# A change to a kernel

A Trainium2 kernel in raw Bass. Each change is traced through the code before it is run; then its result is given, and at the end why.

## The inputs

From the reference program:

~~~python
D_MODEL = 2048
BATCH = 1
SEQ = 256
DEPTH = 1
CHUNK = 64
HEAD_DIM = 128
N_HEADS_SB = 8
N_HEADS_CA = 8
W_SB = N_HEADS_SB * HEAD_DIM
W_CA = N_HEADS_CA * HEAD_DIM
LEFT_CHUNKS = 8
BAND = (LEFT_CHUNKS + 1) * CHUNK
REL_CLIP = 128
N_REL = REL_CLIP + CHUNK
Q_BLOCK = 128
D_FF = -(-8 * D_MODEL // (3 * 256)) * 256
D_PLE = 256
EPS = 1e-6
NEG = -1e30
IN_COLS = 3 * W_SB + 3 * W_CA + 2 * D_MODEL
DEPTH_2 = 2
N_MEM = 256
SC_WIDTH = 1024
SC_KERNEL = 3
SSD_HEADS = 32
SSD_HEAD_DIM = 64
SSD_WIDTH = SSD_HEADS * SSD_HEAD_DIM
SSD_STATE = 128
SSD_GROUPS = 4
SSD_CONV = 4
SSD_CHUNK = 128
SSD_CONV_DIM = SSD_WIDTH + 2 * SSD_GROUPS * SSD_STATE
DT_MIN = 0.001
DT_MAX = 0.1
MLA_HEADS = 16
MLA_Q_RANK = 768
MLA_KV_RANK = 512
MLA_NOPE = 128
MLA_ROPE = 64
MLA_V = 128
MLA_WIDTH = MLA_HEADS * MLA_V
ROPE_THETA = 10000.0
MEM_HEADS = 4
MEM_HEAD_DIM = 128
MEM_WIDTH = MEM_HEADS * MEM_HEAD_DIM
EVEN_IN = sum(EVEN_SPLITS)
EVEN_OUT = SC_WIDTH + SSD_WIDTH + MEM_WIDTH
def setup_inputs(seed=0):
    out = dict(first_inputs(seed))
    for name, value in second_inputs(seed + 1).items():
        if name != "x":
            out[name + "_2"] = value
    return out
def setup_inputs(seed=0):
    import zlib
    import numpy as np
    out = dict(_drawn_inputs(seed))
    spreads = {}
    factors = {'g_ple': 5.52,
     'mem_norm_w_2': 8.0,
     'ssd_conv_b_2': 6.653,
     'mem_k0_2': 3.869,
     'mem_v0_2': 3.078,
     'norm1_w_2': 6.241,
     'mla_q_norm_w_2': 8.0,
     'mla_kv_norm_w_2': 8.0,
     'mem_k1_2': 3.312}
    for name, (base, spread) in spreads.items():
        noise = np.random.default_rng([zlib.crc32(name.encode()), seed]).standard_normal(out[name].shape)
        drawn = base * np.exp(spread * noise) if base else spread * noise
        out[name] = __import__('jax').numpy.asarray(drawn.astype(out[name].dtype))
    for name, factor in factors.items():
        out[name] = (out[name] * factor).astype(out[name].dtype)
    return out
~~~

## The kernel

This version passes the check below. Parts that the changes do not touch are left out, as marked.

~~~python
from contextlib import ExitStack
import numpy as np
import concourse.bass as bass
from concourse import mybir
F32 = mybir.dt.float32
F32R = mybir.dt.float32r
I32 = mybir.dt.int32
ALU = mybir.AluOpType
ACT = mybir.ActivationFunctionType
AX = mybir.AxisListType
P = 128
TOK = 256
TH = TOK // P
D = 2048
NBW = 512
# ... lines 16 to 28 left out
OLW = 448
# ... lines 30 to 35 left out
GATED = 13
# ... lines 37 to 55 left out
SQ = 32
HEAD_AT_UNIT = (1, 3, 6, 9)
class At:
# ... lines 59 to 69 left out
    def landed(self):
# ... lines 71 to 77 left out
def program(nc, io, ctx):
    stream = io["stream"]
    base = (nc.sbuf_base + 63) // 64 * 64
    def place(name, shape, dt, at):
        return nc.alloc_sbuf_tensor_at(name, shape, dt, offset=base + at)
    def sem(name):
        return ctx.enter_context(nc.semaphore(name))
    def dram(name, shape):
        return nc.dram_tensor(name, shape, F32, kind="Internal").ap()
    K = 1024
# ... lines 88 to 90 left out
    AT, WD = 48 * K, 80 * K
    END = WD + 88 * K
# ... lines 93 to 106 left out
    ident = place("ident", [P, P], F32, END + 20 * K)
# ... lines 108 to 147 left out
    o_t = pair("o_t", 20, WD + 20 * K)
    def row_of(at, *items):
        out = []
        for name, shape, dt in items:
            out.append(place(name, shape, dt, at))
            at += (int(np.prod(shape[1:])) * 4 + 31) // 32 * 32
        return out
# ... lines 155 to 166 left out
    dec, u_in, cv, xs, xdt, xde, st = row_of(
        AT, ("dec", [P, TH, HG * P], F32), ("u_in", [P, TH, 768], F32), ("cv", [P, 6, TOK], F32),
        ("xs", [P, TH, NBW], F32), ("xdt", [P, TH, NBW], F32), ("xde", [P, NBW], F32), ("st", [P, NBW], F32))
    th = place("th", [P, 6 * TOK], F32, AT + 8 * K)
    zth = place("zth", [P, TH, NBW], F32, END + 16 * K)
    ac_t = place("ac_t", [64, P], F32, AT + 30 * K)
    mbuf = []
    for n, at in enumerate((AT, WD + 60 * K)):
        mbuf.append(row_of(at, *[(f"m{n}_{name}", shape, F32) for name, shape in (
# ... lines 176 to 183 stand in the diff
        WD + 73 * K, ("kr", [P, TH, 64], F32), ("cosn", [P, TH, 64], F32), ("sinn", [P, TH, 64], F32),
        ("ang", [P, TH, 64], F32), ("ang2", [P, TH, 64], F32), ("ang3", [P, TH, 64], F32),
        ("lz0", [P, H3], F32), ("lz1", [P, H3], F32), ("lp0", [P, H3], F32), ("lp1", [P, H3], F32),
# ... lines 187 to 189 left out
    kr_t = place("kr_t", [P, 2, TOK], F32, END + 16 * K)
    lqk, q_b, lrope0 = row_of(
        XT + 3 * K, ("lqk", [P, 2, 2, TOK], F32), ("q_b", [P, TOK // SQ, 2 * SQ], F32), ("lrope0", [P, TH, P], F32))
    k_b = place("k_b", [P, TOK // SQ, 2 * SQ], F32, WD + 86 * K)
    lv = [place(f"lv{n}", [P, TH, HD], F32, XT + at * K) for n, at in enumerate((14, 10, 11))]
    lrope = (lrope0, place("lrope1", [P, TH, P], F32, WD + 74 * K + 512))
    lr0, lr1, lsm, rswap = row_of(
        WD + 60 * K, ("lr0", [P, TOK], F32), ("lr1", [P, TOK], F32),
        ("lsm", [P, 16], F32), ("rswap", [P, TH, P], F32))
# ... lines 199 to 204 stand in the diff
    turn = [ctx.enter_context(nc.psum_tensor(f"turn{n}", [P, NBW], F32)) for n in range(2)]
    ps_s = ctx.enter_context(nc.psum_tensor("ps_s", [P, NBW], F32))
    ps_y = ctx.enter_context(nc.psum_tensor("ps_y", [P, NBW], F32))
    d_mem = dram("d_mem", (TOK, 4 * NBW))
    d_in = dram("d_in", (TOK, W_IN1))
    d_x = [dram(f"d_x{n}", (TOK, D)) for n in range(3)]
    d_h = dram("d_h", (TOK, NBW))
    d_e = dram("d_e", (8, 4 * P))
    d_skew = dram("d_skew", (P, 8, 4 * P))
    d_ev = dram("d_ev", (TOK, 10240))
    d_ac = dram("d_ac", (TH, 32 * P))
    d_x4 = dram("d_x4", (TOK, D))
# ... lines 217 to 219 left out
    def halves(a):
        return a.rearrange("(t p) n -> p t n", p=P)
# ... lines 222 to 229 left out
    H_MOVES = 16 + 4 * 16
    MEM_C = ((0, 1), (1, 2), (2, 4), (4, 6), (6, 8))
# ... lines 232 to 238 stand in the diff
    turn_hi = sem("turn_hi")
    turn_lo = sem("turn_lo")
# ... lines 241 to 278 left out
    s_ut, s_conv, s_th, s_silu, s_xt, s_cb = (sem(f"s_{n}") for n in ("ut", "conv", "th", "silu", "xt", "cb"))
    s_xs, s_cbm, s_xdt, s_xde, s_min = (sem(f"s_{n}") for n in ("xs", "cbm", "xdt", "xde", "min"))
    s_dec, s_st, s_state, s_m, s_xd, s_y = (sem(f"s_{n}") for n in ("dec", "st", "state", "m", "xd", "y"))
    s_ya, s_yb, s_zth, s_zs, s_yg, s_sq = (sem(f"s_{n}") for n in ("ya", "yb", "zth", "zs", "yg", "sq"))
    s_gm, s_gr, s_tile = (sem(f"s_{n}") for n in ("gm", "gr", "tile"))
    c_in, c_u, c_th, c_zs, c_w, c_ut, c_wt, c_conv, c_y, c_hi, c_lo = (
# ... lines 285 to 291 left out
    l_zs, l_tile = sem("l_zs"), sem("l_tile")
    fin_mul = sem("fin_mul")
    fin_ready, fin_act, fin_out = sem("fin_ready"), sem("fin_act"), sem("fin_out")
    TURN = {"mem": 0, "x": 4, "mix": 8, "ffn": 12, "ffo": 16, "ple": 27, "x3": 31,
            "sy": 35, "x4": 39, "oy": 43}
# ... lines 297 to 303 left out
    def regrouped(a, on=True):
        return a.rearrange("p (b c i) -> p c b i", b=4, i=SQ) if on else natural(a)
    def res_tile(stage, units, b, k, step):
        n, at = divmod(b * units + k - RES_AT[stage][step], units)
# ... lines 308 to 341 left out
    def _(pool):
        def load_tile(src, b, slot, value):
            for s_, v_ in value:
                pool.wait_ge(s_, v_)
            pool.dma_start(xin[slot][:, :, :], src[:, :, bass.ds(b.times(NBW), NBW)])\
                .then_inc(xin_landed[slot], 16)
        def store_tile(dst, b, slot, s_, v_):
            pool.wait_ge(s_, v_)
            pool.dma_start(dst[:, :, bass.ds(b.times(NBW), NBW)], tile[slot][:, :, :])\
                .then_inc(tile_moved[slot], 16)
        def all_stored(count):
            for s in range(2):
                pool.wait_ge(tile_moved[s], 16 * (count + 1))
        pool.dma_start(posi[:, :], io["positions"]).then_inc(tile_moved[0], 16)
        pool.memset(ident[:, :], 0.0).then_inc(zeroed, 1)
# ... lines 357 to 373 left out
        for at in (0, TOK):
# ... lines 375 to 384 left out
        for n in range(4):
# ... lines 386 to 388 left out
            if n == 3:
                pool.wait_ge(turn_lo, 2 * TURN["mem"] + 2 + 2)
# ... lines 391 to 398 left out
        pool.dma_start(pl_row[:, :, :], halves(io["p"])).then_inc(late_in, 16)
# ... lines 400 to 414 left out
        def load_head(j, J, m):
# ... lines 416 to 422 left out
            pool.dma_start(v_h[j][:, :, :], halves(src)).then_inc(at_loaded[j], 16)
# ... lines 424 to 455 left out
        def load_blocks(dst, src, n):
            pool.wait_ge(turned, 2 * n)
            for b in range(P // SQ):
                pool.dma_start(dst[b * SQ:(b + 1) * SQ, :, :],
                               src[:, b * P:(b + 1) * P].rearrange("(a j) n -> j a n", j=SQ)).then_inc(blocks_in, 16)
        for n in range(BY_DVE["out"]):
            pool.wait_ge(tile_ready, n + 3)
            pool.dma_start(halves(d_h), tile[0][:, :, :]).then_inc(blocks_in, 16)
            pool.wait_ge(blocks_in, OUT_MOVES * n + 16)
# ... lines 465 to 467 left out
        def residual(stage, old, new, ready, turns):
            for b in range(2):
                load_tile(halves(old), At(b), b, [])
            for b in range(4):
                s_, v_ = ready(b)
# ... lines 473 to 481 left out
        for n in range(11):
            pool.wait_ge(sums_out, B0["ffn"] + 2 * n + 1 + 3)
            pool.dma_start(halves(d_h), tile[0][:, :, :]).then_inc(cols_in, 16)
            pool.wait_ge(cols_in, H_MOVES * n + 64 + 16)
            pool.wait_ge(turned, 2 * (TURN["ffo"] + n))
            for b in range(P // SQ):
                pool.dma_start(h_b[b * SQ:(b + 1) * SQ, :, :],
                               d_h[:, b * P:(b + 1) * P].rearrange("(a j) n -> j a n", j=SQ)).then_inc(cols_in, 16)
# ... lines 490 to 499 left out
        ev_v = halves(d_ev)
        mem_heads = [d_mem[:, 1024 * n:1024 * (n + 1)].rearrange("(t p) (m h d) -> p m t h d", p=P, m=2, h=4)
                     for n in range(2)]
        def load_mem(n, h, J, src):
            buf, landed = mqkv[n][J % len(mqkv[n])], m_loaded[J % len(mqkv[n])]
            for m in range(2):
                q = src[:, m * NBW:(m + 1) * NBW].rearrange("(t p) (h d) -> p t h d", p=P, h=4)
                pool.dma_start(buf[:, 3 * m, :, :], q[:, :, bass.ds(h, 1), :].rearrange("p t h d -> p t (h d)"))\
                    .then_inc(landed, 16)
                kv = mem_heads[n][:, m, :, bass.ds(h, 1), :].rearrange("p t h d -> p t (h d)")
                pool.dma_start(buf[:, 1 + m, :, :], kv).then_inc(landed, 16)
# ... lines 511 to 529 left out
        def load_u(g):
            pool.dma_start(u_in[:, :, 0:512], ev_v[:, :, bass.ds(g.times(512, 1024), 512)]).then_inc(s_u, 16)
            for m in range(2):
                pool.dma_start(u_in[:, :, 512 + m * P:640 + m * P],
                               ev_v[:, :, bass.ds(g.times(P, 3072 + 512 * m), P)]).then_inc(s_u, 16)
# ... lines 535 to 537 left out
        def load_z(g):
            pool.dma_start(zt[:, :, :], ev_v[:, :, bass.ds(g.times(512, 4096), 512)]).then_inc(s_z, 16)
        load_ac(At(0))
        all_stored(STORED["l2"] + 5)
        load_u(At(0))
        load_z(At(0))
        for b in range(2):
# ... lines 545 to 553 stand in the diff
                pool.wait_ge(s_silu, g.times(1))
                load_u(g)
            store_block(ev_v, "sc", 2 * i, 0, At(12 + 2 * i), 0)
# ... lines 557 to 565 left out
            pool.wait_ge(s_gm, g.times(1))
            pool.tensor_tensor(g_r[:, :], g_ms[:, :], expo[:, :], ALU.pow).then_inc(s_gr, 1)
            store_block(ev_v, "sc", 2 * i + 1, 0, At(13 + 2 * i), 1)
# ... lines 569 to 576 stand in the diff
        pool.wait_ge(mask_ready, 5)
        for at in (0, TOK):
            pool.affine_select(out=causal[:, at:at + P], in_=causal[:, at:at + P], compare_op=ALU.is_ge, fill=NEG,
                               base=0, pattern=[[-1, P]], channel_multiplier=1).then_inc(mask_ready, 1)
        norm(6)
        om_v = halves(d_om)
# ... lines 583 to 620 left out
        for b in range(8):
# ... lines 622 to 625 left out
            if b == 0:
                for s in range(2):
                    pool.wait_ge(tile_moved[s], 16 * (STORED["ukv"] + 1))
                load_rope(0)
                load_q(0)
            if b == 2:
                for s in range(2):
                    pool.wait_ge(tile_moved[s], 16 * (STORED["ukv"] + 1 + 1))
# ... lines 634 to 639 left out
        for j in range(1, 8):
# ... lines 641 to 643 left out
            load_q(j)
            load_k(j)
            for J in (2 * j, 2 * j + 1):
# ... lines 647 to 652 stand in the diff
        for t in range(TH):
            pool.wait_ge(mean_ready, 8 + t)
            pool.tensor_tensor(rstd[:, 14 + t:15 + t], mean[:, 14 + t:15 + t], expo[:, 0:1], ALU.pow)\
                .then_inc(rstd_ready, 1)
    @block.tensor
    def _(pe):
        def unit(u, src, chunk, bank, first, last, width=NBW):
# ... lines 660 to 692 left out
        def turn_tile(n, src, ready, value):
            pe.wait_ge(ready, value)
            for h in range(2):
                pe.wait_ge(turn_lo, n.times(2, h + 1))
# ... lines 697 to 701 left out
                mm.then_inc(turned, 1)
        def source(turns, k):
            if k % 2 == 0:
                pe.wait_ge(turn_lo, 2 * (turns + k // 2) + 4)
# ... lines 706 to 709 left out
        pe.sem_inc(turned, 16)
# ... lines 711 to 713 left out
        for b in range(4):
            pe.wait_ge(sums_out, B0["mem"] + b + 1)
            for k in range(8):
                pe.wait_ge(turn_lo, 2 * TURN["mem"] + 2 + k + 1)
# ... lines 718 to 779 left out
        before = residual("mix", m_t, 8, TURN["mix"], TURN["ffn"], (sums_out, B0["mix"] + 3 + 3),
                          lambda: turn_tile(At(TURN["mix"] + 3), tile[0], tile_ready, 6))
# ... lines 782 to 792 left out
        before = residual("ffo", ff_t, 22, TURN["ffo"], TURN["ple"], (sums_out, B0["ffo"] + 3 + 3), None)
# ... lines 794 to 797 left out
        before = residual("gate", x_t, 8, TURN["ple"], TURN["x3"], (tile_ready, 4 + 3 + 3), before)
        def mem_job(n, J, p):
            _, qk_, pr_, pt_, y_, th_, sm_ = mbuf[n]
# ... lines 801 to 838 left out
        def pair_of(stage, b0, i, per, units, src, chunk, beside=None, turns=None, before=None):
# ... lines 840 to 865 left out
        def time_steps(p):
# ... lines 867 to 878 left out
            if p == 7:
                pe.wait_ge(dt_v, 5)
                nc.tensor.transpose(ps_s[0:64, 0:P], acum[:, :], ident[:, :]).then_inc(pe_once, 1)
        pair_of("ez", 0, 0, 0, 8, x3_t, 0, time_steps)
        def ssd(p, g):
# ... lines 884 to 907 left out
            if p == 9:
                pe.wait_ge(s_xde, n.times(1, 1))
                nc.tensor.matmul(ps_s[:, :], bm_t[:, :], xde[:, :], start=True, stop=True).then_inc(s_st, 1)
            if p == 11:
# ... lines 912 to 919 left out
                pe.wait_ge(turn_lo, 2 * (TURN["sy"] + g) + 2)
                nc.tensor.matmul(ps_y[:, :], cv[:, 5, P:TOK], st[:, :], start=True, stop=True).then_inc(s_y, 1)
        def turn_group(p, n):
            for h in range(2):
                if p == (3 if n < 3 else 1) + 3 * h:
                    pe.wait_ge(s_tile, n + 1)
                    pe.wait_ge(turn_lo, 2 * (TURN["sy"] + n) + h + 2)
                    for c in range(2):
                        for t in range(TH):
                            at = (2 * h + c) * P
                            mm = nc.tensor.transpose(ps_y[:, (c * TH + t) * P:(c * TH + t + 1) * P],
                                                     yb[:, t, at:at + P], ident[:, :])
                    mm.then_inc(turned, 1)
        def sc_beside(p, g):
            ssd(p, g)
            if g:
# ... lines 936 to 965 stand in the diff
            if q == 20:
                pe.wait_ge(c_lo, 2)
# ... lines 968 to 972 left out
        for b in range(3):
            n = B0["olow"] + b
            pe.wait_ge(sums_out, n + 1)
            for k in range(8):
                if (b, k) == (0, TURN_AT):
                    turn_x4(3)
                source(TURN["x4"], k)
# ... lines 980 to 1020 left out
        def latent_heads(p):
            if p == 0:
                mem_job(1, At(7), 7)
            for J in range(16):
# ... lines 1025 to 1042 left out
                if q == 3:
                    pe.wait_ge(l_exp, J + 1)
                    pe.wait_ge(l_qr, min((J + 1) // 2 + 1, 8))
                    for c in range(3):
                        mm = nc.tensor.transpose(turn[1][:, c * P:(c + 1) * P], lp[s][:, c * P:(c + 1) * P],
                                                 ident[:, :])
                    mm.then_inc(l_pt_ps, 1)
                if q == 4:
# ... lines 1051 to 1053 left out
                    v = lv[J % 3]
                    nc.tensor.matmul(ps_y[:, 0:P], lpt[s][:, 0:P], v[:, 0, :], start=True, stop=True)
                    nc.tensor.matmul(ps_y[:, P:TOK], lpt[s][:, P:TOK], v[:, 0, :],
# ... lines 1057 to 1063 stand in the diff
                        pe.wait_ge(turn_lo, 2 * (TURN["oy"] + n) + h + 2)
                        for c in range(2):
                            for t in range(TH):
                                at = n * NBW + (2 * h + c) * P
                                mm = nc.tensor.transpose(turn[0][:, (c * TH + t) * P:(c * TH + t + 1) * P],
                                                         ybuf[:, t, at:at + P], ident[:, :])
                        mm.then_inc(turned, 1)
# ... lines 1071 to 1077 left out
        for b in range(4):
            n = B0["oout"] + b
            pe.wait_ge(sums_out, n + 1)
            for k in range(10 if b < 3 else 10 - SPLIT_T):
                if b == 0:
                    latent_heads(32 + k)
                    if k >= 2:
                        pe.wait_ge(turn_lo, 2 * TURN["oy"] + k - 1 + 2)
# ... lines 1086 to 1088 left out
    def _(act):
        def split(u):
            act.wait_ge(raw_landed[u.slot], u.landed())
# ... lines 1092 to 1100 left out
        def high(n, dst, b, g=None):
            for h in range(2):
                act.wait_ge(turned, n.times(2, h + 1))
# ... lines 1104 to 1112 left out
        def high_blocks(n, src, dst, b, g=None):
            act.wait_ge(turned, 2 * (n + 1))
            if g is None:
                at = dst[0][:, 4 * b:4 * b + 4, :].rearrange("p c t -> p (c t)")
                last = nc.scalar.activation(at, src[:, :], ACT.Copy)
            else:
                for c in range(4):
                    last = nc.scalar.activation(dst[0][:, 4 * b + c, :], src[:, c * TOK:(c + 1) * TOK], ACT.Copy,
                                                scale=gain[:, g + 4 * b + c:g + 4 * b + c + 1])
            last.then_inc(turn_hi, 2)
        def square(src, col, b, count):
            if count is not None:
                act.wait_ge(squared, count)
# ... lines 1126 to 1187 left out
        def attend(p, i):
            for j in range(4):
# ... lines 1190 to 1206 left out
                if p == HEAD_AT_UNIT[j] + 6:
                    act.wait_ge(at_y_ps, J.times(1, 3))
                    head = At(j // 2 + 8 * s, i, 2)
                    nc.scalar.activation(y_t[0][:, bass.ds(head.times(1), 1), :].rearrange("p c t -> p (c t)"),
                                         ps_y[:, 0:TOK], ACT.Copy).then_inc(at_y_hi, 1)
# ... lines 1212 to 1230 left out
        def residual(stage, units, turns, dst, g, col, count, ready, before, gate=None):
# ... lines 1232 to 1235 left out
            def tile_out(b):
                act.wait_ge(*ready(b))
# ... lines 1238 to 1269 left out
        before = residual("mix", 8, TURN["ffn"], x_t, 32, 16, 8, from_sums("mix"),
                          at_turn(lambda: high(At(TURN["mix"] + 3), m_t, At(3))))
        def high_ffn(n, i):
            act.wait_ge(turned, At(TURN["ffo"] + n, i, 1).times(2, 2))
# ... lines 1274 to 1291 left out
        before = residual("ffo", 22, TURN["ple"], x_t, 48, 24, 12, from_sums("ffo"),
                          lambda k: high_ffn(10, 0) if k == 8 else None)
# ... lines 1294 to 1309 left out
        before = residual("gate", 8, TURN["x3"], x3_t, 64, 40, 16, lambda b: (tile_ready, 4 + b + 3),
                          before, ple_gate)
# ... lines 1312 to 1318 left out
        def mem_job(n, J, p, dst, chunk):
            _, qk_, pr_, pt_, y_, th_, sm_ = mbuf[n]
            qkv_ = mqkv[n][J.k % len(mqkv[n])]
            if p == 0:
                act.wait_ge(m_qk_ps, J.times(1, 1))
                nc.scalar.activation(qk_[:, :], turn[0][:, :], ACT.Copy).then_inc(m_qk, 1)
# ... lines 1325 to 1332 left out
            if p == 7:
                act.wait_ge(m_yt_ps, J.times(1, 1))
                nc.scalar.activation(dst[0][:, bass.ds(chunk, 1), :].rearrange("p c t -> p (c t)"),
                                     ps_y[:, TOK:2 * TOK], ACT.Copy, scale=0.5).then_inc(m_hi, 1)
# ... lines 1337 to 1381 left out
        def ssd(p, g):
# ... lines 1383 to 1406 left out
            if p == 9:
                act.wait_ge(s_st, n.times(1, 1))
                nc.scalar.activation(st[:, :], ps_s[:, :], ACT.Copy).then_inc(s_state, 1)
# ... lines 1410 to 1417 left out
        def high_group(p, n):
            for h in range(2):
                if p == (3 if n < 3 else 1) + 3 * h + 1:
                    act.wait_ge(turned, 2 * (TURN["sy"] + n) + h + 1)
# ... lines 1422 to 1434 left out
        def short(k, j):
            if k == 7 * j + 5:
                act.wait_ge(c_u, j + 1)
                nc.scalar.activation(sc_in[:, :, 2, :], sc_in[:, :, 3, :], ACT.Tanh, scale=0.5).then_inc(c_th, 1)
            if k == 7 * j + 11:
                act.wait_ge(c_y, j + 1)
                nc.scalar.activation(z_t[0][:, 20 + 4 * j:24 + 4 * j, :].rearrange("p c t -> p (c t)"),
                                     sc_y[:, :], ACT.Copy).then_inc(c_hi, 1)
# ... lines 1443 to 1486 left out
        def omem_beside(p):
# ... lines 1488 to 1494 left out
            if p == 14:
                act.wait_ge(pe_once, 7 - 2)
                nc.scalar.activation(kr_t[:, :, :].rearrange("p a t -> p (a t)"), ps_s[:, :], ACT.Copy).then_inc(act_once, 1)
# ... lines 1498 to 1517 left out
        def latent_heads(p):
            if p == 0:
                mem_job(1, At(7), 7, o_t, 19)
            for J in range(16):
                s, q = J % 2, p - 2 * J
                if q == 0:
                    if J % 2 == 0:
                        act.wait_ge(l_qr_ps, J // 2 + 1)
                        nc.scalar.activation(lr[J // 2 % 2][:, :], turn[1][:, 0:TOK], ACT.Copy).then_inc(l_qr, 1)
                if q == 1:
                    act.wait_ge(l_max, J + 1)
                    for x, w in enumerate((slice(0, P), slice(P, H3))):
                        last = nc.scalar.activation(lp[s][:, w], lz[s][:, w], ACT.Exp,
# ... lines 1531 to 1537 stand in the diff
                        w = slice(4 * n + 2 * h, 4 * n + 2 * h + 2)
                        nc.scalar.activation(o_t[0][:, w, :].rearrange("p c t -> p (c t)"), turn[0][:, :],
                                             ACT.Copy).then_inc(turn_hi, 1)
        act.wait_ge(cc, 4)
        for n in range(4):
# ... lines 1543 to 1548 left out
            if n >= 2:
                act.wait_ge(l_tile, n - 1)
# ... lines 1551 to 1562 left out
        for t in range(TH):
# ... lines 1564 to 1572 left out
            for b in range(2, 4):
                act.wait_ge(fin_act, 2 * t + b - 1)
                act.dma_start(halves(io["out"])[:, t, b * NBW:(b + 1) * NBW], res[:, b, t, :]).then_inc(act_moved, 16)
    @block.vector
    def _(dve):
# ... lines 1578 to 1589 left out
        def low(n, dst, b, g=None):
            for h in range(2):
                dve.wait_ge(turn_hi, n.times(2, h + 1))
                if g is None:
                    w = bass.ds(b.times(4, 2 * h), 2)
                    last = nc.vector.tensor_tensor(
                        dst[1][:, w, :].rearrange("p c t -> p (c t)"), turn[h][:, :],
                        dst[0][:, w, :].rearrange("p c t -> p (c t)").bitcast(F32), ALU.subtract)
                else:
                    for c in range(2):
                        w = bass.ds(b.times(4, 2 * h + c), 1)
                        last = nc.vector.scalar_tensor_tensor(
                            out=dst[1][:, w, :].rearrange("p c t -> p (c t)"),
                            in0=turn[h][:, c * TOK:(c + 1) * TOK],
                            scalar=gain[:, bass.ds(b.times(4, 2 * h + c + g), 1)],
# ... lines 1605 to 1612 stand in the diff
        def low_blocks(n, src, dst, b, g=None):
            dve.wait_ge(turn_hi, 2 * (n + 1))
            if g is None:
                w = slice(4 * b, 4 * b + 4)
                last = nc.vector.tensor_tensor(dst[1][:, w, :].rearrange("p c t -> p (c t)"), src[:, :],
                                               dst[0][:, w, :].rearrange("p c t -> p (c t)").bitcast(F32),
                                               ALU.subtract)
            else:
                for c in range(4):
                    last = nc.vector.scalar_tensor_tensor(
                        out=dst[1][:, 4 * b + c, :], in0=src[:, c * TOK:(c + 1) * TOK],
                        scalar=gain[:, g + 4 * b + c:g + 4 * b + c + 1],
                        in1=dst[0][:, 4 * b + c, :].bitcast(F32), op0=ALU.mult, op1=ALU.subtract)
            last.then_inc(turn_lo, 2)
        def mean_squares(r, col, count):
            dve.wait_ge(squared, count)
# ... lines 1629 to 1639 left out
        dve.sem_inc(turn_lo, 2)
# ... lines 1641 to 1652 left out
        def low_cols(dst, src, chunk, g, n):
# ... lines 1654 to 1658 left out
            last.then_inc(turn_lo, 1)
# ... lines 1660 to 1687 left out
        def attend(p, i):
            for j in range(4):
# ... lines 1690 to 1732 left out
                if p == HEAD_AT_UNIT[j] + 5:
                    dve.wait_ge(at_pt_ps, J.times(1, 1))
                    nc.vector.tensor_copy(p_t[s][:, :], turn[1][:, 0:H3]).then_inc(at_pt, 1)
# ... lines 1736 to 1749 left out
        for n in range(4):
# ... lines 1751 to 1765 left out
            dve.wait_ge(turned, 2 * (TURN["mix"] + n))
# ... lines 1767 to 1774 left out
        def residual(stage, units, turns, dst, g, add, before, norm_of=None):
# ... lines 1776 to 1813 left out
        before = residual("mix", 8, TURN["ffn"], x_t, 32, add_to("mix", 8),
                          at_turn(lambda: low(At(TURN["mix"] + 3), m_t, At(3))))
# ... lines 1816 to 1835 left out
        def next_ffn(p, n, i):
            if p == 6:
                dve.wait_ge(cols_in, At(n, i, 1).times(H_MOVES, 64 + H_MOVES))
                nc.vector.transpose(h_t[:, :].rearrange("p (c a i) -> p c a i", c=4, i=SQ),
                                    h_b[:, :, :].rearrange("p a (c i) -> p c a i", c=4)).then_inc(turned, 2)
            if p == 9:
                dve.wait_ge(turn_hi, At(TURN["ffo"] + n, i, 1).times(2, 2))
                w = bass.ds(At(n, i, 1).times(4), 4)
                nc.vector.tensor_tensor(ff_t[1][:, w, :].rearrange("p c t -> p (c t)"), h_t[:, :],
                                        ff_t[0][:, w, :].rearrange("p c t -> p (c t)").bitcast(F32),
                                        ALU.subtract).then_inc(turn_lo, 2)
# ... lines 1847 to 1850 left out
        before = residual("ffo", 22, TURN["ple"], x_t, 48, add_to("ffo", 22), lambda k: next_ffn(k, 10, 0))
# ... lines 1852 to 1873 left out
        before = residual("gate", 8, TURN["x3"], x3_t, 64, ple_add, before, (3, 24, 16))
        def mem_job(n, J, p, dst, chunk):
            _, qk_, pr_, pt_, y_, th_, sm_ = mbuf[n]
# ... lines 1877 to 1889 left out
            if p == 4:
                dve.wait_ge(m_pt_ps, J.times(1, 1))
                nc.vector.tensor_copy(pt_[:, :], turn[1][:, :]).then_inc(m_pt, 1)
# ... lines 1893 to 1931 left out
        def time_steps(p):
            if p == 0:
                summed(At(U0["dt"]))
                nc.vector.tensor_copy(dt_t[:, :], ps_y[0:32, 0:TOK]).then_inc(dt_v, 1)
# ... lines 1936 to 1954 left out
            if p == 5:
                dve.wait_ge(pe_once, 3)
                nc.vector.tensor_copy(acum[:, :], ps_y[:, 64:128]).then_inc(dt_v, 1)
# ... lines 1958 to 1960 left out
            if p == 7:
                dve.wait_ge(pe_once, 4)
                nc.vector.tensor_copy(ac_t[:, :], ps_s[0:64, 0:P]).then_inc(dt_v, 1)
# ... lines 1964 to 1968 left out
        def ssd(p, g):
            n = At(g)
            if p in (0, 1, 2):
                back = p + 1
# ... lines 1973 to 2050 left out
        def low_group(p, n):
            for h in range(2):
                if p == (3 if n < 3 else 1) + 3 * h + 1:
                    dve.wait_ge(turn_hi, 2 * (TURN["sy"] + n) + h + 1)
                    for c in range(2):
                        ch = 4 * n + 2 * h + c
                        last = nc.vector.scalar_tensor_tensor(
                            out=z_t[1][:, ch, :], in0=ps_y[:, c * TOK:(c + 1) * TOK], scalar=gain[:, 96 + ch:97 + ch],
                            in1=z_t[0][:, ch, :].bitcast(F32), op0=ALU.mult, op1=ALU.subtract)
                    last.then_inc(turn_lo, 1)
        def sc_beside(p, g):
            ssd(p, g)
            if g:
                low_group(p, g - 1)
        for g in range(4):
# ... lines 2066 to 2072 stand in the diff
                dve.wait_ge(c_th, j + 1)
                nc.vector.scalar_tensor_tensor(out=sc_in[:, :, 3, :], in0=sc_in[:, :, 2, :], scalar=1.0,
                                               in1=sc_in[:, :, 3, :], op0=ALU.add, op1=ALU.mult)\
                    .then_inc(c_zs, 1)
                dve.wait_ge(c_zs, j + 1)
# ... lines 2078 to 2091 stand in the diff
                        else:
                            last = nc.vector.scalar_tensor_tensor(
# ... lines 2094 to 2106 stand in the diff
                nc.vector.tensor_tensor(z_t[1][:, w, :].rearrange("p c t -> p (c t)"), sc_y[:, :],
                                        z_t[0][:, w, :].rearrange("p c t -> p (c t)").bitcast(F32),
                                        ALU.subtract).then_inc(c_lo, 1)
# ... lines 2110 to 2237 left out
        def latent_heads(p):
            if p == 0:
                mem_job(1, At(7), 7, o_t, 19)
            for J in range(16):
                s, q = J % 2, p - 2 * J
                sums = lsm[:, 8 * s:8 * s + 8]
                if q == 1:
                    dve.wait_ge(l_scores, J + 1)
                    nc.vector.scalar_tensor_tensor(out=lz[s][:, :], in0=ps_s[:, 0:H3], scalar=L_SCALE,
                                                   in1=causal[:, :], op0=ALU.mult, op1=ALU.add).then_inc(l_z, 1)
                    dve.wait_ge(l_z, J + 2)
                    for x, w in enumerate((slice(0, P), slice(P, H3))):
                        last = nc.vector.tensor_reduce(sums[:, x:x + 1], lz[s][:, w], AX.X, ALU.max, negate=True)
                    last.then_inc(l_max, 1)
                if q == 2:
                    dve.wait_ge(l_exp, J + 1)
                    nc.vector.reciprocal(sums[:, 4:6], sums[:, 2:4]).then_inc(l_inv, 1)
                if q == 3:
                    dve.wait_ge(l_pt_ps, J + 1)
                    nc.vector.tensor_copy(lpt[s][:, :], turn[1][:, 0:H3]).then_inc(l_pt, 1)
                if q == 4:
# ... lines 2259 to 2267 stand in the diff
                turn_pair((p + 1) // 4)
            for n in range(4):
                if p == GATED + 8 * n - 2:
                    dve.wait_ge(l_y, 4 * n + 5)
                    dve.wait_ge(l_zs, n + 1)
# ... lines 2273 to 2280 stand in the diff
                                                o_t[0][:, w, :].rearrange("p c t -> p (c t)").bitcast(F32),
                                                ALU.subtract).then_inc(turn_lo, 1)
# ... lines 2283 to 2329 left out
def tiles_of(w, width=NBW):
    k, n = w.shape
    w = w.reshape(k // (UCH * P), UCH, P, n // width, width).transpose(3, 0, 2, 1, 4)
    return w.reshape(-1, P, UCH * width)
def pairs_of(w):
    return w.reshape(len(w), 8, 2, P // SQ, SQ).transpose(0, 1, 3, 2, 4).reshape(len(w), -1)
def regroup(w):
    return w.reshape(len(w), -1, 4, 4, SQ).transpose(0, 1, 3, 2, 4).reshape(len(w), -1)
def kernel(**inputs):
    import numpy as np
    import concourse.bacc as bacc
    from concourse.bass_utils import run_bass_kernel_spmd as run
    a = {k: np.asarray(v) for k, v in inputs.items()}
    mem = np.concatenate([a[n] for n in ("mem_k0_2", "mem_v0_2", "mem_k1_2", "mem_v1_2")], axis=1)
    ffn = a["w_ffn_in"][0].reshape(D, 2, 11, 4, 4, SQ).transpose(0, 2, 1, 4, 3, 5).reshape(D, -1)
    sb, ca = (tiles_of(a[n][0]).reshape(4, 4, P, UW) for n in ("w_sb_out", "w_ca_out"))
# ... lines 2346 to 2353 stand in the diff
    first = [14 * b + k for b, k in EOUT_ORDER]
    w1 = a["w_in1_2"]
    uq = a["mla_w_uq_2"].reshape(768, 16, 192)
    uq = np.concatenate([pairs_of(uq[:, :, :P]), uq[:, :, P:].reshape(768, -1)], axis=1)
    ukv = a["mla_w_ukv_2"].reshape(512, 16, 2, P)
    ukv = np.stack([pairs_of(ukv[:, :, 0]).reshape(512, 4, NBW), ukv[:, :, 1].reshape(512, 4, NBW)], axis=2)
    out1 = np.concatenate([a["w_out1_2"][D:], a["w_out1_2"][:D]])
    win = a["w_in"][0]
    qkv = win[:, :6144].reshape(D, 2, 3, 8, 4, SQ)
    qk = qkv[:, :, :2].transpose(0, 1, 3, 4, 2, 5).reshape(D, 2, -1)
    win = np.concatenate([np.concatenate([qk, qkv[:, :, 2].reshape(D, 2, -1)], axis=2).reshape(D, -1), win[:, 6144:]],
                         axis=1)
    units = [tiles_of(mem), tiles_of(win),
             np.stack([sb, ca], axis=1).reshape(-1, P, UW),
             tiles_of(a["w_mix_out"][0]), tiles_of(ffn), tiles_of(a["w_ffn_out"][0]),
# ... lines 2369 to 2375 stand in the diff
        "mla_q_norm_w_2", "mla_kv_norm_w_2")])
    arrays = {
        "stream": stream, "gain_cols": gains.T, "x": a["x"][0], "mem": a["mem_2"][0], "p": a["p"][0, 0],
        "mem_cols": a["mem_2"][0].T.reshape(16, P, TOK).transpose(1, 0, 2),
        "x_cols": a["x"][0].T.reshape(16, P, TOK).transpose(1, 0, 2),
        "rel_bias": a["rel_bias"][0], "g_final": a["g_final"], "final_norm": a["final_norm_w_2"],
        "conv_cols": np.concatenate([a[n].reshape(-1, P) for n in (
            "sc_conv_w_2", "ssd_conv_w_2", "ssd_conv_b_2")]).T,
        "rowb": np.concatenate([a[n] for n in ("ssd_dt_bias_2", "ssd_a_log_2", "ssd_d_2")]),
        "inv": (10000.0 ** (-np.arange(32) / 32)).astype(np.float32), "positions": a["positions_2"].reshape(TH, P).T,
    }
    arrays = {k: np.ascontiguousarray(v) for k, v in arrays.items()}
# ... lines 2388 to 2394 left out
~~~

## The check

Each version is built for the chip and then run in the instruction-level simulator with its race detector on. The run must end, and the outputs must be finite and agree with the reference within bounds. A version can fail by a data race, a semaphore race, a deadlock, NaN or inf, wrong values, a read of memory that it has not written, or a refusal by the build. The simulator fills memory that was never written with NaN and refuses most reads of bytes that still belong to an earlier tile.

## Change 1, to the kernel above

~~~diff
--- before.py
+++ after.py
@@ -176,8 +176,9 @@
             ("qkv", [P, 4, TH, HD]), ("qk_t", [P, 2 * TOK]), ("prob", [P, 2 * TOK]), ("p_t", [P, 2 * TOK]),
             ("y", [P, TH, HD]), ("th", [P, TH, HD]), ("sm", [P, 8]))]))
     mqkv = [[mbuf[0][0]], [mbuf[1][0], place("m1_qkv_b", [P, 4, TH, HD], F32, XT + 10 * K)]]
-    sc_in, sc_cv, sc_y = row_of(AT, ("sc_in", [P, TH, 4, NBW], F32), ("sc_cv", [P, 4, TOK], F32),
-                                ("sc_y", [P, 4 * TOK], F32))
+    sc_in, sc_cv, sc_y, sc_u, sc_w = row_of(
+        AT, ("sc_in", [P, TOK // SQ, 4, P], F32), ("sc_cv", [P, 4, TOK], F32), ("sc_y", [P, 4 * TOK], F32),
+        ("sc_u", [P, 4, TOK], F32), ("sc_w", [P, 4, TOK], F32))
     lat, = row_of(WD + 20 * K, ("lat", [P, TH, 1344], F32))
     ybuf, = row_of(WD, ("ybuf", [P, TH, D], F32))
     (kr, cosn, sinn, ang, ang2, ang3, lz0, lz1, lp0, lp1, lpt0, lpt1) = row_of(
@@ -199,6 +200,8 @@
     lr = (lr0, lr1)
     causal = place("causal", [P, H3], F32, END + 21 * K)
     lat_junk = place("lat_junk", [P, 2560], F32, XT + 3 * K)
+    o_b = place("o_b", [P, TOK // SQ, P], F32, END + 8 * K)
+    o_r = place("o_r", [P, 4 * TOK], F32, END + 12 * K)
     zgt = place("zgt", [P, TH, NBW], F32, WD + 64 * K)
     res, fin = row_of(WD + 60 * K, ("res", [P, 4, TH, NBW], F32), ("fin", [P, D], F32))
     acc = [ctx.enter_context(nc.psum_tensor(f"acc{n}", [P, NBW], F32)) for n in range(4)]
@@ -232,7 +235,7 @@
     mem_in = [sem(f"mem_in{n}") for n in range(3)]
     cols_in = sem("cols_in")
     act_moved = sem("act_moved")
-    blocks_in = sem("blocks_in")
+    blocks_in, heads_in = sem("blocks_in"), sem("heads_in")
     OUT_MOVES, RES_MOVES = 16 + 4 * 16, 4 * 16
     BLOCKS = {"out": 0, "mix": 0, "ffo": 3, "gate": 7, "eout": 10}
     turned = sem("turned")
@@ -545,9 +548,10 @@
             store_block(ev_v, "ez", b, 0, At(10 + b), b)
         all_stored(STORED["l2"] + 6)
         def load_short(j):
-            for t in range(TH):
-                pool.dma_start(sc_in[:, t, :, :].rearrange("p a n -> p (a n)"),
-                               ev_v[:, t, 6144 + 2048 * j:6144 + 2048 * (j + 1)]).then_inc(c_in, 16)
+            for b in range(P // SQ):
+                w = 6144 + 2048 * j + NBW * b
+                pool.dma_start(sc_in[b * SQ:(b + 1) * SQ, :, :, :].rearrange("p a k n -> p a (k n)"),
+                               d_ev[:, w:w + NBW].rearrange("(a j) n -> j a n", j=SQ)).then_inc(c_in, 16)
         def sc_pair(i, last):
             g = At(1 + i)
             if not last:
@@ -569,8 +573,8 @@
         for n in range(4):
             sc_pair(n, n == 3)
         all_stored(STORED["eout"])
-        pool.wait_ge(c_ut, 2)
-        pool.wait_ge(c_wt, 2)
+        pool.wait_ge(c_ut, 1)
+        pool.wait_ge(c_wt, 1)
         load_short(1)
         residual("eout", d_x[2], d_x4, lambda b: (sums_out, B0["eout"] + b + 3), "x4")
         pool.memset(causal[:, :], 0.0).then_inc(mask_ready, 1)
@@ -647,6 +651,7 @@
                 load_v(J)
         pool.wait_ge(l_tile, 4)
         pool.dma_start(fin[:, :], io["final_norm"].partition_broadcast(P)).then_inc(late_in, 16)
+        pool.wait_ge(turn_lo, 2 * (TURN["oy"] + 3) + 2)
         for b in range(4):
             free = [] if b < 2 else [(sums_out, B0["oout"] + b + 1)]
             load_tile(halves(d_x4), At(b), b % 2, free)
@@ -936,30 +941,12 @@
                 turn_group(p, g - 1)
         for g in range(4):
             pair_of("sc", 2 * g, 0, 0, 8, x3_t, 0, lambda p: sc_beside(p, g))
-        def short(p, j):
-            if p == 8 + 7 * j:
-                if j:
-                    pe.wait_ge(c_y, j)
-                else:
-                    pe.wait_ge(turn_lo, 2 * TURN["x4"] + 2)
-                pe.wait_ge(c_u, j + 1)
-                pe.wait_ge(c_w, j + 1)
-                for src, banks, s_ in ((sc_in[:, :, 1, :], turn, c_ut), (sc_in[:, :, 0, :], (ps_s, ps_y), c_wt)):
-                    for h in range(2):
-                        for c in range(2):
-                            for t in range(TH):
-                                mm = nc.tensor.transpose(
-                                    banks[h][:, (c * TH + t) * P:(c * TH + t + 1) * P],
-                                    src[:, t, (2 * h + c) * P:(2 * h + c + 1) * P], ident[:, :])
-                        mm.then_inc(s_, 1)
         def turn_x4(b):
             turn_tile(At(TURN["x4"] + b), tile[b % 2], sums_out, B0["eout"] + b + 3)
         for q, (b, k) in enumerate(EOUT_ORDER):
             if k == 0:
                 pe.wait_ge(sums_out, B0["eout"] + b + 1)
             turn_group(q, 3)
-            for j in range(2):
-                short(q, j)
             if q == 6:
                 pe.wait_ge(turn_lo, 2 * TURN["x4"] + 2)
                 pe.wait_ge(m_lo, 5)
@@ -1057,7 +1044,7 @@
                                      start=True, stop=False)
                     nc.tensor.matmul(ps_y[:, P:TOK], lpt[s][:, TOK:H3], v[:, 1, :],
                                      start=False, stop=True).then_inc(l_y_ps, 1)
-            for n in range(4):
+            for n in range(3, 4):
                 for h in range(2):
                     if p == GATED + 8 * n + 2 * h:
                         pe.wait_ge(l_tile, n + 1)
@@ -1531,7 +1518,20 @@
                                                     bias=lsm[:, 8 * s + x:8 * s + x + 1],
                                                     accum_out=lsm[:, 8 * s + 2 + x:8 * s + 3 + x])
                     last.then_inc(l_exp, 1)
-            for n in range(4):
+            for n in range(3):
+                if p == GATED + 8 * n - 1:
+                    act.wait_ge(l_tile, n + 1)
+                    act.dma_start(halves(d_h), ybuf[:, :, n * NBW:(n + 1) * NBW]).then_inc(heads_in, 16)
+                if p == GATED + 8 * n + 1:
+                    act.wait_ge(heads_in, OUT_MOVES * n + 16)
+                    if n:
+                        act.wait_ge(turned, 2 * (TURN["oy"] + n))
+                    for b in range(P // SQ):
+                        act.dma_start(o_b[b * SQ:(b + 1) * SQ, :, :],
+                                      d_h[:, b * P:(b + 1) * P].rearrange("(a j) n -> j a n", j=SQ)).then_inc(heads_in, 16)
+                if p == GATED + 8 * n + 5:
+                    high_blocks(TURN["oy"] + n, o_r, o_t, n)
+            for n in range(3, 4):
                 for h in range(2):
                     if p == GATED + 8 * n + 2 * h:
                         act.wait_ge(turned, 2 * (TURN["oy"] + n) + h + 1)
@@ -1605,8 +1605,8 @@
                             in1=dst[0][:, w, :].rearrange("p c t -> p (c t)").bitcast(F32),
                             op0=ALU.mult, op1=ALU.subtract)
                 last.then_inc(turn_lo, 1)
-        def turn_blocks(n, count, src, dst):
-            dve.wait_ge(blocks_in, count)
+        def turn_blocks(n, count, src, dst, landed=blocks_in):
+            dve.wait_ge(landed, count)
             dve.wait_ge(turn_lo, 2 * n + 2)
             nc.vector.transpose(dst[:, :].rearrange("p (c a i) -> p c a i", c=4, i=SQ),
                                 src[:, :, :].rearrange("p a (c i) -> p c a i", c=4)).then_inc(turned, 2)
@@ -2066,7 +2066,7 @@
             splits("sc", 16, 16 * g, 0, 0, lambda k: sc_beside(k, g))
         def short(k, j):
             if k == 7 * j + 4:
-                dve.wait_ge(c_in, 32 * (j + 1))
+                dve.wait_ge(c_in, 64 * (j + 1))
                 nc.vector.tensor_tensor(sc_in[:, :, 1, :], sc_in[:, :, 1, :], sc_in[:, :, 2, :], ALU.mult)\
                     .then_inc(c_u, 1)
             if k == 7 * j + 6:
@@ -2078,14 +2078,20 @@
                 nc.vector.scalar_tensor_tensor(out=sc_in[:, :, 0, :], in0=sc_in[:, :, 3, :], scalar=0.5,
                                                in1=sc_in[:, :, 0, :], op0=ALU.mult, op1=ALU.mult)\
                     .then_inc(c_w, 1)
+            for at, src, dst, ready, done in ((6, 1, sc_u, c_u, c_ut), (7, 0, sc_w, c_w, c_wt)):
+                if k == 7 * j + at:
+                    dve.wait_ge(ready, j + 1)
+                    dve.wait_ge(c_y, j)
+                    nc.vector.transpose(dst[:, :, :].rearrange("p c (a i) -> p c a i", i=SQ),
+                                        sc_in[:, :, src, :].rearrange("p a (c i) -> p c a i", i=SQ)).then_inc(done, 1)
             if k == 7 * j + 8:
-                dve.wait_ge(c_ut, 2 * j + 2)
+                dve.wait_ge(c_ut, j + 1)
                 for tap in (2, 1, 0):
                     back = 2 - tap
                     if back:
                         dve.wait_ge(c_conv, 3 * j + back)
                     for c in range(4):
-                        u = turn[c // 2][:, c % 2 * TOK:c % 2 * TOK + TOK - back]
+                        u = sc_u[:, c, 0:TOK - back]
                         w = col2[:, 8 * tap + 4 * j + c:8 * tap + 4 * j + c + 1]
                         if back == 0:
                             last = nc.vector.tensor_scalar(sc_cv[:, c, :], u, w, None, ALU.mult)
@@ -2094,13 +2100,11 @@
                                 out=sc_cv[:, c, back:], in0=u, scalar=w, in1=sc_cv[:, c, back:],
                                 op0=ALU.mult, op1=ALU.add)
                     last.then_inc(c_conv, 1)
-                dve.wait_ge(c_wt, 2 * j + 2)
+            if k == 7 * j + 9:
+                dve.wait_ge(c_wt, j + 1)
                 dve.wait_ge(c_conv, 3 * j + 3)
-                for h in range(2):
-                    last = nc.vector.tensor_tensor(
-                        sc_y[:, 2 * h * TOK:2 * (h + 1) * TOK], (ps_s, ps_y)[h][:, :],
-                        sc_cv[:, 2 * h:2 * h + 2, :].rearrange("p c t -> p (c t)"), ALU.mult)
-                last.then_inc(c_y, 1)
+                nc.vector.tensor_tensor(sc_y[:, :], sc_w[:, :, :].rearrange("p c t -> p (c t)"),
+                                        sc_cv[:, :, :].rearrange("p c t -> p (c t)"), ALU.mult).then_inc(c_y, 1)
             if k == 7 * j + 11:
                 dve.wait_ge(c_hi, j + 1)
                 w = slice(20 + 4 * j, 24 + 4 * j)
@@ -2259,9 +2263,11 @@
                     dve.wait_ge(l_y_ps, J + 3)
                     dve.wait_ge(l_inv, J + 1)
                     for t in range(TH):
-                        last = nc.vector.tensor_scalar(ybuf[:, t, J * P:(J + 1) * P],
-                                                       ps_y[:, t * P:(t + 1) * P], sums[:, 4 + t:5 + t], None,
-                                                       ALU.mult)
+                        y_ = ybuf[:, t, J // 4 * NBW:(J // 4 + 1) * NBW].rearrange("p (b c i) -> p b c i", b=4, i=SQ)
+                        y_ = y_[:, :, J % 4, :] if J < 12 else ybuf[:, t, J * P:(J + 1) * P]
+                        z_ = ps_y[:, t * P:(t + 1) * P]
+                        last = nc.vector.tensor_scalar(y_, z_.rearrange("p (b i) -> p b i", i=SQ) if J < 12 else z_,
+                                                       sums[:, 4 + t:5 + t], None, ALU.mult)
                     last.then_inc(l_y, 1)
             if p % 4 == 3 and (p + 1) // 4 < 8:
                 rotate((p + 1) // 4)
@@ -2273,8 +2279,12 @@
                     y_ = ybuf[:, :, n * NBW:(n + 1) * NBW]
                     nc.vector.scalar_tensor_tensor(out=y_, in0=tile[n % 2][:, :, :], scalar=0.5, in1=y_,
                                                    op0=ALU.mult, op1=ALU.mult).then_inc(l_tile, 1)
+                if n < 3 and p == GATED + 8 * n + 4:
+                    turn_blocks(TURN["oy"] + n, OUT_MOVES * (n + 1), o_b, o_r, heads_in)
+                if n < 3 and p == GATED + 8 * n + 7:
+                    low_blocks(TURN["oy"] + n, o_r, o_t, n)
                 for h in range(2):
-                    if p == GATED + 8 * n + 2 * h:
+                    if n == 3 and p == GATED + 8 * n + 2 * h:
                         dve.wait_ge(turn_hi, 2 * (TURN["oy"] + n) + h + 1)
                         w = slice(4 * n + 2 * h, 4 * n + 2 * h + 2)
                         nc.vector.tensor_tensor(o_t[1][:, w, :].rearrange("p c t -> p (c t)"), turn[0][:, :],
@@ -2346,8 +2356,7 @@
     w0 = a["w_in0_2"]
     ein = np.concatenate([w0[:, 9248:EVW], w0[:, 6144:9216], w0[:, 4096:6144]], axis=1)
     dt = w0[:, 9216:9248].reshape(16, P, 32).transpose(1, 0, 2).reshape(1, P, -1)
-    short = np.concatenate([w0[:, 1024 * m + NBW * j:1024 * m + NBW * (j + 1)]
-                            for j in range(2) for m in range(4)], axis=1)
+    short = w0[:, :4096].reshape(D, 4, 2, 4, 4, SQ).transpose(0, 2, 4, 1, 3, 5).reshape(D, -1)
     out0 = np.concatenate([a["w_out0_2"][1024:], a["w_out0_2"][:1024]])
     split = BY_DVE["eout"] * NBW
     out0 = tiles_of(np.concatenate([regroup(out0[:, :split]), out0[:, split:]], axis=1))
@@ -2369,7 +2378,7 @@
              tiles_of(a["w_ple_in"][0]), tiles_of(a["w_ple_gate"][0]),
              tiles_of(ein[:, :10 * NBW]), dt, tiles_of(ein[:, 10 * NBW:]), tiles_of(short), out0[first], out0[28:],
              tiles_of(w1[:, :3 * OLW], OLW), tiles_of(w1[:, 3392:]), tiles_of(uq),
-             tiles_of(ukv.reshape(512, -1)), tiles_of(w1[:, 3 * OLW:3392]), tiles_of(out1)]
+             tiles_of(ukv.reshape(512, -1)), tiles_of(np.concatenate([regroup(w1[:, 3 * OLW:2880]), w1[:, 2880:3392]], axis=1)), tiles_of(out1)]
     stream = np.concatenate([np.pad(u, ((0, 0), (0, 0), (0, UW - u.shape[2]))) for u in units])
     gains = np.concatenate([a[n].reshape(-1, P) for n in (
         "mem_norm_w_2", "g_mix", "g_ffn", "g_ple", "norm0_w_2", "norm1_w_2", "ssd_norm_w_2",
~~~

### Trace

1. The hunks in order.
- `sc_in` becomes [P, 8, 4, 128]; `sc_u` and `sc_w` are added behind `sc_y` at AT.
- `o_b` and `o_r` are placed at END+8K and END+12K.
- Semaphore `heads_in` is new.
- `load_short` issues four block DMAs instead of two, and its guards change to 1.
- Pool waits on `turn_lo` before the last `xin` loads.
- PE loses `short`, and its "oy" transposes remain only for n = 3.
- ACT stores `ybuf` to `d_h`, reloads it into `o_b` and runs `high_blocks`.
- `turn_blocks` takes a semaphore.
- DVE transposes `sc_in` into `sc_u` and `sc_w`, and conv reads SBUF.
- DVE writes `ybuf` in regrouped order for J < 12 and runs turn/low blocks.
- The host permutes `short` and the gate columns of `w1`.

2. Space at AT. `sc_in` is 8·4·128·4 = 16384 bytes, the same as before. Adding `sc_cv` 4K, `sc_y` 4K, `sc_u` 4K and `sc_w` 4K gives exactly 32K, and WD − AT = 32K. The row ends at WD with nothing over.

3. Which older tenants lie under AT+24K to 32K? `dec` takes 8K if HG is 8 (its line is left out), `u_in` 6K, `cv` 6K and `xs` 4K. Then `xdt` is at 24K, `xde` at 28K and `st` at 30K, with `ac_t` also at 30K. `st` already replaces `ac_t`. The last `st` read is the PE matmul that increments `s_y` for g = 3. PE matmuls complete in program order, so PE's `xdt` and `xde` reads end earlier. DVE consumes that product in its "sc" code before its "eout" code, where `sc_u` is first written. The exact `s_y` wait is in a left-out line. `mbuf[0]` needs about 12K and stays inside `sc_in`.

4. Short layout. `short` becomes columns (j, b, m, c, i), that is 2048j + 512b + 128m + 32c + i. `load_short` puts token 32a+r, columns `w:w + NBW`, into partition 32b+r, index a, with 512 columns read as (m, c, i). Source and destination are both [32, 8, 512]. Partitions come only from dim 0 of the SBUF side.
The transpose takes partition 32b+r, (a, c, i) to partition 32b+i, chunk c, token 32a+r. The channel is 128c+32b+i, which is natural order, so `col2[:, 8 * tap + 4 * j + c]` still fits. Both views are [P, 4, 8, 32] in float32, the form `turn_blocks` already uses. The last trip, j = 1, b = 3, reads columns 9728 to 10240, the end of `d_ev`.

5. Short semaphores, j = 0. DVE at k = 4 waits `c_in` 64 = 4·16 and increments `c_u`. At k = 6 it produces `c_w`, then waits `c_u` 1 and `c_y` 0 and writes `sc_u` (`c_ut` 1). At k = 7 it waits `c_w` 1 and writes `sc_w` (`c_wt` 1). At k = 8 it waits `c_ut` 1, and taps wait `c_conv` 1 and 2. At k = 9 it waits `c_wt` 1 and `c_conv` 3.
The same-engine read-after-write on DVE is not safe by itself, as the Trainium skill's VectorE page warns. Each new one has a completion wait.
For j = 1: k = 11 waits `c_in` 128; k = 13 waits `c_u` 2 and `c_y` 1, so conv 0 has left `sc_u`; k = 14 likewise covers `sc_w`; k = 15 and 16 wait `c_ut` 2, `c_wt` 2 and `c_conv` 6; k = 18 finishes `c_lo` 2, which PE wants at q = 20.

6. May `load_short(1)` overwrite too early? Pool waits `c_ut` 1 and `c_wt` 1. The second follows `c_w`, which follows `c_zs` and ACT's `c_th`. All four slots are therefore consumed. The second group of `c_in` increments cannot help meet the wait for 64, because DVE passed it before `c_ut`.

7. Removed PE `short`. Its waits on `turn_lo`, `c_u`, `c_w` and `c_y` go with its writes to `turn`, `ps_s` and `ps_y`. PE still has `pe.wait_ge(turn_lo, 2 * TURN["x4"] + 2)` at q = 6, and `turn_tile` keeps its own `turn_lo` waits. Conv operands are now all SBUF starting at partition 0. No PSUM access was added here.

8. "oy" data path. For J < 12, head J goes to columns n·512 + 128b + 32(J%4) + i, shapes [P, 4, 32] on both sides. The gate columns 1344:2880 are 1536 = 3·512 and `regroup` gives (n, b, c, i), so the multiply pairs like with like. The fourth block stays natural, and so does J ≥ 12. After the block transpose, chunk 4n+c, partition 32b+i is head 4n+c, dim 32b+i, which is what `out1` expects.

9. "oy" order, n = 0. DVE's `l_tile` 1 comes at p = 11. ACT at p = 12 stores (`heads_in` 16) and at p = 14 waits 16, then issues four loads (80). The DMA page's rule that a dependent DMA needs the first one's full completion is met. DVE at p = 17 waits 80 and `turn_lo` 88, which is 2·43+2. ACT at p = 18 waits `turned` 88; DVE at p = 20 lowers, bringing `turn_lo` to 90.
For n = 1 the store at p = 20 needs `l_tile` 2, produced by DVE at p = 19, after its p = 17 wait for 80. Hence the reads of `d_h` are complete before it is rewritten. The loads at p = 22 wait `heads_in` 96 and `turned` 88, so `o_b` has been consumed. For n = 2 the waits are 176 and 240, and `turn_lo` reaches 94 at p = 36.

10. Joining n = 3. PE at p = 37 waits `turn_lo` 94, ACT waits `turned` 93 (92 + 1), and DVE waits `turn_hi` 93. At p = 39 each is one more. In "oout", k = 6 asks for 2·43+7 = 93 and DVE reaches 94 at p = 36; k = 9 asks for 96, reached by the p = 39 half. No printed wait closes a cycle.

11. Does ACT's earlier block at p = 12 deadlock with `l_zs`? DVE at p = 11 needs `l_zs` 1. The lines placing that increment are left out. Formerly ACT blocked at p = 13 through PE's `turned`, which itself needed `l_tile` 1, so the margin shrank by one step. The printed lines show no cycle, but this stays open as a risk.

12. What lies at END+8K to 16K? The placements of `xin` and `tile` are left out. The new pool wait of 2·46+2 = 94 stands exactly before the `xin` loads and is reached only after `low_blocks` for n = 2, the last read of `o_r`. If these bytes are `xin`, that wait orders the reuse. The earlier `xin` readers are in the "eout" residual on DVE, before `l_tile`. Pool waits on nothing that depends on its own later loads.

13. Weighing. Layouts, counts and cross-engine orders agree for both rewritten paths. The riskiest new access is the reuse of `d_h` and `o_b` through ACT's queue; it is closed by `act.wait_ge(l_tile, n + 1)` following DVE's `heads_in` wait, and by `act.wait_ge(turned, 2 * (TURN["oy"] + n))`. What remains is the unseen tenancy at END+8K and the unseen place of `l_zs`. The forecast is a pass.

Verdict before the run: it passes the check (chance of passing: 79 in 100).

### Result

The version passed the check. It also gave the right result on a Trainium2 chip.

## Why change 1 passed

A near version failed with a data race:

~~~text
RaceCondition: Single-core race (core 0)
WRITE(xin1_69) without proper synchronization with prior op READ(o_r_210) which is DVE instruction #1770, but this WRITE is only synchronized with DVE instructions through #1768. The current op is SDMA packets on SWDGE queue 0 (qPoolDynamic) engines 0,1,2,3,4,5,6,7,8,9,10,11,12,13,14,15 (#476 on engine 0).
Prior Instruction I-16685 : DVE TensorTensor out=[dt.float32r@o_t_lo_125_set+2048:[[5120, 128], [1, 1024]]] in=[dt.float32@o_r_210_set:[[1024, 128], [1, 1024]], dt.float32@o_t_hi_124_set+2048:[[5120, 128], [1, 1024]]] op=AluOpType.subtract  update:S[turn_lo]+=2
[cut]
~~~

From that version to this one:

~~~diff
--- before.py
+++ after.py
@@ -652,4 +652,5 @@
         pool.wait_ge(l_tile, 4)
         pool.dma_start(fin[:, :], io["final_norm"].partition_broadcast(P)).then_inc(late_in, 16)
+        pool.wait_ge(turn_lo, 2 * (TURN["oy"] + 3) + 2)
         for b in range(4):
             free = [] if b < 2 else [(sums_out, B0["oout"] + b + 1)]
~~~

The weak point is the new buffer `o_r`, which reuses bytes that `xin` takes back. The message shows this by pairing `WRITE(xin1_69)` with `READ(o_r_210)`.

The last reader of `o_r` is `low_blocks(TURN["oy"] + n, o_r, o_t, n)` for n = 2, at p = 13 + 16 + 7 = 36. The fourth `l_tile` increment comes at p = 13 + 24 - 2 = 35. Without the added line, Pool goes from `pool.wait_ge(l_tile, 4)` to `load_tile(halves(d_x4), At(b), b % 2, free)`. Its `free` is empty for b < 2, so the b = 1 load into `xin[1]` is unordered with the p = 36 read.

The message fits: the write is ordered through DVE #1768, while the reader is #1770, a subtract that does `S[turn_lo]+=2`.

The added `pool.wait_ge(turn_lo, 2 * (TURN["oy"] + 3) + 2)` waits for 94. The n = 2 block starts from 92 and reaches 94 only when that subtract completes. `o_b` needs less: its last read is the n = 2 transpose at p = 33, already before the fourth `l_tile`. The rule, from the message, is that a DMA write must be synchronized with earlier compute instructions that read the same bytes. The loads keep this order.

The trace in hindsight. The forecast was right. Step 12 decided it: it tied the wait for 94 to the last read of `o_r`. Step 13 ranked the `d_h` and `o_b` reuse as riskiest; the near run broke at `o_r` against `xin1`, which the trace had closed only conditionally, "If these bytes are `xin`". The message settles that condition for `o_r`. The pass settles, for the simulator, the order of `l_zs` in step 11 and the reuse of `xdt` and `st` in step 3; both steps rested on left-out lines. Step 12's placement of `xin`, its claim about earlier `xin` readers and step 3's HG of 8 were guesses. The chip run gave the right result for this version; the near version on a chip is not run.

To carry over. When a new buffer borrows the bytes of a later load's target, find its last reader and check that the load waits, directly or through another engine's wait, on a semaphore raised by that reader or by a later compute instruction or drain on the same engine. An increment one step earlier on the same engine, as `l_tile` was here, does not cover it.
